# A change to a kernel

A Trainium2 kernel in raw Bass. Each change is traced through the code before it is run; then its result is given, and at the end why.

## The inputs

From the reference program:

~~~python
D_MODEL = 1024
BATCH = 1
SEQ = 256
DEPTH = 2
CHUNK = 64
N_MIXERS = 4
N_A = len(range(0, DEPTH, N_MIXERS))
N_B = len(range(1, DEPTH, N_MIXERS))
N_C = len(range(2, DEPTH, N_MIXERS))
N_D = len(range(3, DEPTH, N_MIXERS))
EPS = 1e-6
Q_BLOCK = 128
MLA_HEADS = 16
MLA_NOPE = 64
MLA_ROPE = 32
MLA_QK = MLA_NOPE + MLA_ROPE
MLA_V = 64
MLA_Q_RANK = 384
MLA_KV_RANK = 256
ROPE_BASE = 10000.0
ML_HEADS = 4
ML_QK = D_MODEL // 8
ML_V = D_MODEL // 4
GATE_CAP = 15.0
GLA_HEADS = 4
GLA_K = D_MODEL // 8
GLA_V = D_MODEL // 4
GLA_GATE_RANK = 16
GLA_TAU = 16.0
CONV_WIDTH = 31
D_FF = 4 * D_MODEL
N_A_LAYERS = DEPTH // 2
N_B_LAYERS = DEPTH - N_A_LAYERS
D_FF_2 = 2816
CONV_WIDTH_2 = 3
N_HEADS = 16
N_KV_GROUPS = 4
HEADS_PER_GROUP = N_HEADS // N_KV_GROUPS
HEAD_DIM = D_MODEL // N_HEADS
N_BRANCH = 3
CMP_BLOCK = 32
CMP_STRIDE = 16
CMP_HIDDEN = 2 * HEAD_DIM
SLC_BLOCK = 64
N_SELECT = 16
WINDOW = 512
N_BUCKETS = 32
MAX_EXACT = N_BUCKETS // 2
MAX_DISTANCE = 4096
NEG = -1e30
def setup_inputs(seed=0):
    out = dict(first_inputs(seed))
    for name, value in second_inputs(seed + 1).items():
        if name != "x":
            out[name + "_2"] = value
    return out
def setup_inputs(seed=0):
    import zlib
    import numpy as np
    out = dict(_drawn_inputs(seed))
    spreads = {}
    factors = {'norm_mix': 2.83,
     'mla_q_norm': 8.0,
     'mla_kv_norm': 8.0,
     'mla_q_gain': 8.0,
     'mla_k_gain': 8.0,
     'mlstm_head_norm': 6.938,
     'ffn1_norm_2': 8.0,
     'mix_norm_2': 3.63,
     'ffn2_norm_2': 21.486,
     'attn_q_norm_2': 27.336,
     'kv_norm_2': 26.603,
     'k_norm_2': 23.448,
     'cmp_pe_k_2': 106.845,
     'cmp_pe_v_2': 199.555,
     'rel_bias_2': 29.062}
    for name, (base, spread) in spreads.items():
        noise = np.random.default_rng([zlib.crc32(name.encode()), seed]).standard_normal(out[name].shape)
        drawn = base * np.exp(spread * noise) if base else spread * noise
        out[name] = __import__('jax').numpy.asarray(drawn.astype(out[name].dtype))
    for name, factor in factors.items():
        out[name] = (out[name] * factor).astype(out[name].dtype)
    return out
~~~

## The kernel

This version passes the check below. Parts that the changes do not touch are left out, as marked.

~~~python
from contextlib import ExitStack
import numpy as np
import concourse.bass as bass
from concourse import mybir
F32 = mybir.dt.float32
F32R = mybir.dt.float32r
ACT = mybir.ActivationFunctionType
ALU = mybir.AluOpType
AX_X = mybir.AxisListType.X
P = 128
S = 256
TB = S // P
# ... lines 13 to 21 left out
H, NOPE, ROPE, VD = 16, 64, 32, 64
QK = NOPE + ROPE
HALF = ROPE // 2
KQ, KKV = Q_RANK // P, KV_RANK // P
# ... lines 26 to 31 left out
G, HG, DH = 4, 4, 64
NC, CSTRIDE, CBLOCK = 15, 16, 32
# ... lines 34 to 66 left out
def constants():
# ... lines 68 to 71 left out
    put("blockdiag", np.kron(np.eye(2), np.ones((DH, DH))))
    put("causal", np.triu(np.ones((P, P))))
    put("select", np.kron(np.eye(MH), np.ones((1, P))))
# ... lines 75 to 82 left out
    hot[bucket, np.arange(2 * S)] = rel >= 0
    hot[BUCKETS] = np.where(rel < 0, NEG, 0.0)
    put("onehot", hot)
    freq = np.float32(10000.0) ** (-np.arange(HALF, dtype=np.float32) / np.float32(HALF))
    ang = (np.arange(S, dtype=np.float32)[:, None] * freq[None, :]).astype(np.float32)
    for name, f in (("cos", np.concatenate([np.cos(ang)] * 2, axis=1)), ("sin", np.concatenate([-np.sin(ang), np.sin(ang)], axis=1))):
        put(name, f.reshape(TB, P, ROPE).transpose(1, 0, 2).reshape(P, TB * ROPE))
    put("valid", (np.arange(S) >= CBLOCK - 1).astype(np.float32).reshape(TB, P).T)
    put("groups", np.kron(np.eye(G), np.ones((NC, 1))))
    at = CONST["onehot"]
    for tb in range(TB):
        c[QK + tb, at + tb * P:at + tb * P + 64] = 1.0
        c[QK + tb, at + S + tb * P + 64:at + S + (tb + 1) * P] = NEG
    return c
def build(nc, x_in, tiles, vecs, rows, consts, rel_bias, w1c_k, w1c_v, w2c_k, w2c_v, y_out):
    ctx = ExitStack()
    with ctx:
        def sb(name, shape, dt=F32):
            return ctx.enter_context(nc.sbuf_tensor(name, shape, dt))
        def sem(name):
            return ctx.enter_context(nc.semaphore(name))
        raw = [sb(f"raw{s}", [P, TILE]) for s in range(RING)]
        w_hi = [sb(f"w_hi{s}", [P, TILE], F32R) for s in range(RING)]
        w_lo = [sb(f"w_lo{s}", [P, TILE], F32R) for s in range(RING)]
        x = sb("x", [P, KD * S])
        scratch = sb("scratch", [P, 12 * S])
        half, fsum, sq = ([scratch[:, (4 * j + s) * S:(4 * j + s + 1) * S] for s in range(4)] for j in range(3))
        sil = [sb(f"sil{s}", [P, S]) for s in range(2)]
        vec = sb("vec", [P, N_VEC])
        row = sb("row", [P, N_ROW])
        con = sb("con", [P, N_CONST])
        ones = sb("ones", [P, P])
        eps = sb("eps", [P, 1])
        std = sb("std", [P, 64])
        rstd = sb("rstd", [P, 64])
        ssq = sb("ssq", [P, S])
        stdb = sb("stdb", [P, S])
        rb = sb("rb", [P, S])
        rs = sb("rs", [P, S])
        relb = sb("relb", [BUCKETS + 1, H])
        bias_row = sb("bias_row", [H, 2 * S])
        kT = sb("kT", [P, 4 * S])
        vtok = sb("vtok", [P, TB * 2 * G * (DH + 1) + P - DH - 1])
        kcT = sb("kcT", [P, G * NC])
        vc = sb("vc", [P, G * DH])
        sb("apart", [P, 120])
        with nc.sbuf_tensor("os", [P, KD * 2 * S], F32R) as os_:
            pass
        bias = sb("bias", [P, H * S])
        with nc.sbuf_tensor("w1c_all", [P, 2 * 16 * P], F32) as w1c_all:
            pass
        xs = sb("xs", [P, KD * 2 * S], F32R)
        sb("apart_h", [P, 128])
        with nc.sbuf_tensor("hs", [P, FF1 * 2 * S], F32R) as hs:
            pass
        arena = sb("arena", [P, FF1 * 2 * S])
        def part(at, n):
            return arena[:, at:at + n]
        psum = ctx.enter_context(nc.psum_tensor("psum", [P, 8 * BANK], F32))
        def bank(b, a=0, z=BANK, p=slice(None)):
            return psum[p, b * BANK + a:b * BANK + z]
        def const(name, a, z, p=slice(None)):
            at = CONST[name]
            return con[p, at + a:at + z]
        ident = const("ident", 0, P)
        STAT, RB = 4, 5
        tile_loaded = [sem(f"tile_loaded{s}") for s in range(RING)]
        hi_ready, lo_ready = sem("hi_ready"), sem("lo_ready")
        tile_done = sem("tile_done")
        out_read = sem("out_read")
        half_ready = sem("half_ready")
        vec_loaded, loaded = sem("vec_loaded"), sem("loaded")
        x_loaded = [sem(f"x_loaded{j}") for j in range(4)]
        n_gates = sem("n_gates")
        const_ready = sem("const_ready")
        ssq_ready = sem("ssq_ready")
        stat_done, std_ready = sem("stat_done"), sem("std_ready")
        sq_ready = sem("sq_ready")
        xhi_ready, xs_ready = sem("xhi_ready"), sem("xs_ready")
        hhi_ready, hs_ready = sem("hhi_ready"), sem("hs_ready")
# ... lines 163 to 168 stand in the diff
        head_sq, head_sum, head_std = sem("head_sq"), sem("head_sum"), sem("head_std")
        head_k, a_mask, a_rows, a_rope = sem("head_k"), sem("a_mask"), sem("a_rows"), sem("a_rope")
        cq_added = sem("cq_added")
        a_keys, pool_step = sem("a_keys"), sem("pool_step")
        a_st, a_turn, a_qkT, a_s, a_max, a_exp = (sem(f"a_{n}") for n in ("st", "turn", "qkT", "s", "max", "exp"))
        a_pT, a_pTs, a_pv, a_o = (sem(f"a_{n}") for n in ("pT", "pTs", "pv", "o"))
        o_turn = {n: sem(f"turn_{n}") for n in ("o_a", "o_m", "o_n")}
        m_gates, m_tanh, m_rows, m_at, m_cols, m_floor, m_bcd, m_st, m_logw, m_exp, m_ptd = (
            sem(f"m_{n}") for n in ("gates", "tanh", "rows", "at", "cols", "floor", "bcd", "st", "logw", "exp", "ptd"))
        m_one_, m_num, m_hd, m_sqd, m_stdd, m_gated = (sem(f"m_{n}") for n in ("one", "num", "hd", "sqd", "stdd", "gated"))
        c_loaded, c_loaded2, c_sqd, c_sum, c_std, c_bias, c_gelu, c_kc, c_kcsqd, c_kcss, c_kcstdd = (
            sem(f"c_{n}") for n in ("loaded", "loaded2", "sqd", "sum", "std", "bias", "gelu", "kc", "kcsqd", "kcss", "kcstdd"))
        c_flat_, c_swap, c_swapped = (sem(f"c_{n}") for n in ("flat", "swap", "swapped"))
        c_kn, c_kt, c_kT, c_hd, c_vcd, c_end = (sem(f"c_{n}") for n in ("kn", "kt", "kT", "hd", "vcd", "end"))
        n_gturn, n_sqd, n_sum, n_std_, n_root, n_scaled, n_turn, n_qTd, n_cs, n_clog, n_cexp, n_cTs, n_co = (
            sem(f"n_{n}") for n in ("gturn", "sqd", "sum", "std", "root", "scaled", "turn", "qTd", "cs", "clog", "cexp", "cTs", "co"))
        n_s, n_log, n_exp, n_pT, n_pTd, n_pv, n_od, n_added, n_oo = (
            sem(f"n_{n}") for n in ("s", "log", "exp", "pT", "pTd", "pv", "od", "added", "oo"))
        half0, hid0, sil0, n_half, n_hid, n_sil = {}, {}, {}, 0, 0, 0
        SCALED = ["down_0", "down_1", "out_0", "out_1", "out_2", "out_3"]
        for name, _, outs in STAGES:
            half0[name], hid0[name], sil0[name] = n_half, n_hid, n_sil
            kind = name.split("_")[0]
            if kind == "up":
                n_half += outs
            n_hid += {"up": outs, "glu": outs // 2, "cin": outs // 3}.get(kind, 0)
            n_sil += {"glu": outs // 2}.get(kind, 0)
        RES = [n for n, _, _ in STAGES if n.split("_")[0] in ("wo", "down", "out", "cout")]
        POOL_TILES = [(TILE0["uq"] + 2, TILE0["wo_a"] + RING), (TILE0["mv"] + RING, TILE0["wo_m"] + RING), (TILE0["nq"] + RING, TILE0["wo_n"] + RING)]
        DVE_TILES = [(0, POOL_TILES[0][0]), (POOL_TILES[0][1], POOL_TILES[1][0]), (POOL_TILES[1][1], POOL_TILES[2][0]), (POOL_TILES[2][1], N_TILES)]
        class Steps:
            def __init__(self):
                self.base, self.n = 0, 0
            def mark(self, ins):
                ins.then_inc(dve_step, 1)
                self.n += 1
                return self.base + self.n
        def at(t, start, n):
            return t[:, start:start + n] if isinstance(start, int) else t[:, bass.ds(start, n)]
        cqf = part(0, (KQ + KKV) * S)
        q_tok = part(2048, TB * H * QK)
        k_tok = part(2048 + 3072, TB * H * NOPE)
        v_tok = part(2048 + 5120, TB * H * (VD + 1))
        v3 = v_tok.rearrange("p (n c) -> p n c", c=VD + 1)
        o_tok = part(0, TB * H * VD)
        kr_tok = part(9248, TB * ROPE)
        ss = part(9312, 4 * H + 2)
        rope_t = [part(9408 + P * j, P) for j in range(2)]
        mscr = [part(9664 + 1024 * j, 1024) for j in range(3)]
        HEAD_SQ = [(k_tok[:, tb * 1024:(tb + 1) * 1024], NOPE, 2 * H + tb * H) for tb in range(TB)] + [(kr_tok, ROPE, 4 * H)]
        HEAD_SQ += [(q_tok[:, tb * 1536 + j * 768:tb * 1536 + (j + 1) * 768], QK, tb * H + j * 8) for j in range(2) for tb in range(TB)]
        prob = [part(9664 + 384 * j, 384) for j in range(2)]
        probT = [part(9664 + 768 + 384 * j, 384) for j in range(2)]
        q_st = [part(12736 + 768 * j, TB * 2 * QK) for j in range(2)]
        k_st = [part(12736 + 768 * j + 384, TB * 2 * QK) for j in range(2)]
        qkT = [part(14272 + 512 * j, 512) for j in range(2)]
        mx, nmx, rinv = ([part(15296 + 8 * j + 2 * u, TB) for u in range(4)] for j in range(3))
        turn_bank, score_bank = ([(OUT0["uv"] + j + k) % 4 for k in range(2)] for j in (0, 2))
        gq, gk = row[:, ROW["q_gain"]:ROW["q_gain"] + QK], row[:, ROW["k_gain"]:ROW["k_gain"] + QK]
        kr3 = kr_tok.rearrange("p (t h d) -> p t h d", t=TB, h=1)
        cos, sin = (con[:, CONST[n]:CONST[n] + TB * ROPE].rearrange("p (t d) -> p t d", t=TB) for n in ("cos", "sin"))
        def rotate(engine, then, v, heads):
            a, b = (t[:, 0:TB * heads * ROPE].rearrange("p (t h d) -> p t h d", t=TB, h=heads) for t in rope_t)
            c4, s4 = (t.unsqueeze(2).to_broadcast([P, TB, heads, ROPE]) for t in (cos, sin))
            engine.tensor_tensor(a, v, c4, ALU.mult)
            engine.tensor_tensor(b[:, :, :, 0:HALF], v[:, :, :, HALF:], s4[:, :, :, 0:HALF], ALU.mult)
            then(engine.tensor_tensor(b[:, :, :, HALF:], v[:, :, :, 0:HALF], s4[:, :, :, HALF:], ALU.mult))
            return engine.tensor_tensor(v, a, b, ALU.add)
        ASQ = part(2048, KD * S)
        def ahead(step, i, u, n):
            if not (isinstance(i, int) and 4 * i + u + n >= H):
                step(i + 1 if u + n >= 4 else i, (u + n) % 4)
        def heads_loop(engine, *steps_):
            def four(i):
                for u in range(4):
                    for step in steps_:
                        step(i, u)
            four(0)
            with engine.Fori(1, H // 4 - 1) as i:
                four(i)
# ... lines 249 to 257 left out
        m_row = [arena[0:MH, 6208 + j * S:6208 + (j + 1) * S] for j in range(8)]
# ... lines 259 to 333 left out
        def _(sp):
# ... lines 335 to 358 left out
        def _(pool):
            pool.memset(ones[:, :], 1.0).then_inc(const_ready, 1)
# ... lines 361 to 367 left out
            def stage(h, first):
                def cols(t, size):
# ... lines 370 to 374 left out
                then.n = first
                qs, ks = (t[h // 2 % 2].rearrange("p (t h d) -> p t h d", t=TB, h=2) for t in (q_st, k_st))
                rk = cols(rstd[:, 2 * H:4 * H], 1)
                gains = gq.unsqueeze(1).unsqueeze(1).to_broadcast([P, TB, 2, QK])
                pool.tensor_tensor(ks[:, :, :, 0:NOPE], cols(k_tok, NOPE), rk.to_broadcast([P, TB, 2, NOPE]), ALU.mult)
                pool.tensor_tensor(ks[:, :, :, NOPE:QK], kr3.to_broadcast([P, TB, 2, ROPE]), rk.to_broadcast([P, TB, 2, ROPE]), ALU.mult)
                then(pool.tensor_tensor(qs, cols(q_tok, QK), gains, ALU.mult))
                rotate(pool, then, qs[:, :, :, NOPE:QK], 2).then_inc(a_st, 1)
            pool.wait_ge(loaded, 16 * 3)
            for j in range(2):
                pool.tensor_copy(qkT[j][QK:QK + TB, :], const("onehot", 0, 2 * S, slice(QK, QK + TB))).then_inc(a_rows, 1)
# ... lines 386 to 423 left out
        def _(act):
# ... lines 425 to 442 left out
            def used(name, tiles_, first=0):
                for t in range(TILE0[name] + first, TILE0[name] + tiles_):
# ... lines 445 to 478 left out
            def up(name):
                t0, o0 = TILE0[name], OUT0[name]
                with act.Fori(0, FF1 // 4) as i:
                    for u in range(4):
# ... lines 483 to 488 left out
                        act.activation(at(hs, i * (8 * S) + u * 2 * S, S), fsum[b][:, :], ACT.Copy).then_inc(hhi_ready, 1)
            def glu(name, between=None):
                t0, o0 = TILE0[name], OUT0[name]
                between = between or {}
                def four(i):
                    for u in range(4):
# ... lines 495 to 498 left out
                        else:
                            act.activation(at(hs, i * (4 * S) + (u // 2) * 2 * S, S), fsum[(o0 + u) % 4][:, :],
# ... lines 501 to 509 left out
            def conv():
                name = "cin"
                t0, o0 = TILE0[name], OUT0[name]
                with act.Fori(0, KD // 4) as i:
                    for u in range(12):
                        split(t0 + u + RING, i * 3)
                        if u % 3 == 2:
                            m = u // 3
                            act.wait_ge(out_read, i * 12 + (o0 + u + 1))
                            act.activation(at(hs, i * (8 * S) + m * 2 * S, S), conv_y[m % 2], ACT.Copy).then_inc(hhi_ready, 1)
            def mla():
# ... lines 521 to 558 left out
                def turned(i, u):
                    act.wait_ge(a_turn, i * 4 + (u + 1))
                    act.activation(qkT[u % 2][0:QK, :], bank(turn_bank[u % 2], 0, 512, slice(0, QK)), ACT.Copy).then_inc(a_qkT, 1)
# ... lines 562 to 589 left out
            def mlstm():
# ... lines 591 to 599 left out
                act.activation(m_tf, m_nb, ACT.Ln, bias=ones[0:MH, 0:1]).then_inc(m_tanh, 1)
# ... lines 601 to 652 left out
            def other_rows(o):
                act.wait_ge(c_swap, o + 1)
                blk, g = c_blk[o // 2], 2 * (o % 2)
                act.activation(blk[0:DH, :, g + 1], by_step(bank(6 + o % 2, 0, S, slice(0, DH)), 0), ACT.Copy)
                act.activation(blk[DH:P, :, g], by_step(bank(6 + o % 2, 0, S, slice(DH, P)), 1), ACT.Copy).then_inc(c_swapped, 1)
# ... lines 658 to 811 left out
        def _(dve):
# ... lines 813 to 817 left out
            def take_lo(t, q=0):
# ... lines 819 to 821 left out
                if isinstance(q, int) and t + RING * q in (first for first, _ in DVE_TILES if first):
# ... lines 823 to 847 left out
            def plain(name, outs, dst, p=slice(None), lo=False, between=None):
# ... lines 849 to 856 left out
            def narrow(name, width, out_bank=None):
                b = OUT0[name] % 4
                dve.wait_ge(tile_done, TILE0[name] + 1)
                dve.tensor_copy(fsum[b][0:width, :], bank(out_bank or b, 0, S, slice(0, width))).then_inc(out_read, 1)
# ... lines 861 to 922 left out
            def h_lo(name, src, chunk, count):
                dve.wait_ge(hhi_ready, count)
                dve.tensor_tensor(at(hs, chunk + S, S), src, hi_of(at(hs, chunk, S)), ALU.subtract).then_inc(hs_ready, 1)
# ... lines 926 to 998 left out
            def mla():
# ... lines 1000 to 1008 left out
                first, second = (ASQ[:, 0:2 * KQ * S].rearrange("p (k s) -> p k s", s=KQ * S)[:, :, n * S:(n + 1) * S] for n in range(2))
                then(dve.tensor_tensor(first, first, second, ALU.add))
# ... lines 1011 to 1015 left out
                def head_sums(n):
                    src, d, first = HEAD_SQ[n]
                    w = src.shape[-1]
                    dve.wait_ge(head_sq, n + 1)
                    dve.tensor_reduce(ss[:, first:first + w // d], mscr[n % 3][:, 0:w].rearrange("p (n d) -> p n d", d=d), AX_X, ALU.add)\
# ... lines 1021 to 1043 left out
                dve.tensor_scalar(bias_row[:, :], bank(6, 0, 2 * S, slice(0, H)), -1.0, None, ALU.mult).then_inc(bias_done, 1)
# ... lines 1045 to 1079 left out
                def outputs(i, u):
# ... lines 1081 to 1083 left out
                    first = i * (4 * VD) + u * VD
                    o = o3[:, :, first:first + VD] if isinstance(i, int) else o3[:, :, bass.ds(first, VD)]
# ... lines 1086 to 1101 left out
            def mlstm():
# ... lines 1103 to 1105 left out
                for o, (dst, b) in enumerate(((m_ti, "b_i"), (m_tf, "b_f"))):
                    k = OUT0["mgate"] + o
                    dve.wait_ge(tile_done, TILE0["mgate"] + o + 1)
                    dve.tensor_tensor(dst, bank(k % 4, 0, S, slice(0, MH)), rb[0:MH, :], ALU.mult).then_inc(out_read, 1)
# ... lines 1110 to 1187 left out
            def nsa_kv():
# ... lines 1189 to 1206 left out
                for o in range(4):
# ... lines 1208 to 1212 left out
                    for e, own in enumerate((g, g + 1)):
                        rows = slice(e * DH, (e + 1) * DH)
# ... lines 1215 to 1237 left out
            def compressed():
# ... lines 1239 to 1244 left out
                for e in range(2):
                    rows = slice(e * DH, (e + 1) * DH)
# ... lines 1247 to 1252 left out
                dve.tensor_tensor(vc[0:n, :].rearrange("p (g d) -> p g d", g=G),
                                  bank(7, 0, DH, slice(0, n)).unsqueeze(1).to_broadcast([n, G, DH]),
                                  const("groups", 0, G, slice(0, n)).unsqueeze(2).to_broadcast([n, G, DH]), ALU.mult).then_inc(c_end, 1)
            def nsa():
# ... lines 1257 to 1281 left out
                def compressed_logits(g):
                    views = [(cl3[tb][:, 8 * g:8 * g + 8, 0:c], c, first) for tb, (c, first) in enumerate(((NC0, 9), (NC, 1)))]
                    for tb, (cl, c, first) in enumerate(views):
                        raw_ = bank(n_bank[tb], SIDE, BANK).rearrange("p (j x) -> p j x", j=4)[:, :, 0:2 * NC]
                        ins = dve.tensor_tensor(cl.rearrange("p (j e) c -> p j e c", e=2),
                                                raw_.rearrange("p j (e c) -> p j e c", e=2)[:, :, :, 0:c],
                                                b4[:, 8 * g:8 * g + 8, first:first + c, CSTRIDE - 1].rearrange("p (j e) c -> p j e c", e=2),
                                                ALU.add)
                    then(ins)
                    for tb, (cl, c, _) in enumerate(views):
                        ins = dve.tensor_reduce(cmx3[:, tb, 8 * g:8 * g + 8], cl, AX_X, ALU.min)
                    then(ins)
                    for tb, (cl, c, _) in enumerate(views):
# ... lines 1295 to 1299 left out
                def compressed_scales(g):
                    dve.wait_ge(n_cexp, 2 * g + 2)
                    mine = slice(8 * g, 8 * g + 8)
                    for tb, c in enumerate((NC0, NC)):
                        ins = dve.tensor_reduce(crs3[:, tb, mine], cl3[tb][:, mine, 0:c], AX_X, ALU.add)
                    then(ins)
                    then(dve.reciprocal(crs3[:, :, mine], crs3[:, :, mine]))
                    then(dve.tensor_tensor(csc3[:, :, mine], crs3[:, :, mine], gate4[:, :, mine, 0], ALU.mult))
                    valid = const("valid", 0, TB).unsqueeze(2).to_broadcast([P, TB, 8])
                    then(dve.tensor_tensor(csc3[:, :, mine], csc3[:, :, mine], valid, ALU.mult))
                def compressed_outputs(g, tb):
                    if g:
                        dve.wait_ge(n_oo, 4)
                    src = psum[:, 0:4 * BANK].rearrange("p (b c) -> p b c", b=4)[:, :, SIDE:].rearrange("p b (e d) -> p b e d", e=2)
                    dve.tensor_tensor(n_oc[:, tb * 512:(tb + 1) * 512].rearrange("p (b e d) -> p b e d", b=4, e=2), src,
                                      csc3[:, tb, 8 * g:8 * g + 8].rearrange("p (b e) -> p b e", b=4).unsqueeze(3).to_broadcast([P, 4, 2, DH]),
                                      ALU.mult).then_inc(n_co, 1)
                def logits(k, e):
                    h = 2 * k + e
                    dve.wait_ge(n_s, h + 1)
                    if k >= 2:
                        dve.wait_ge(n_exp, h - 3)
                    for tb, (a, z) in enumerate([(0, P), (P, 3 * P)]):
                        table = bias[:, h * S + (P if tb == 0 else 0):(h + 1) * S]
                        for br in range(2):
                            m = 2 * tb + br
                            ins = dve.tensor_tensor_reduce(out=n_l[h % 4][:, br * 384 + a:br * 384 + z], in0=bank(n_bank[2 * e + br], a, z), in1=table,
                                                           scale=1.0, scalar=3.0e38, op0=ALU.add, op1=ALU.min,
                                                           accum_out=n_mn[h % 4][:, m:m + 1])
                    ins.then_inc(n_log, 1)
                def outputs(k, e):
                    h = 2 * k + e
                    dve.wait_ge(n_pv, h + 1)
                    pv = bank(6 + e).rearrange("p (n c) -> p n c", c=P)
                    ri, sc = n_ri[h % 4], n_sc[h % 4]
                    then(dve.reciprocal(ri.unsqueeze(2), pv[:, :, DH:DH + 1]))
                    then(dve.tensor_tensor(sc.rearrange("p (t b) -> p t b", b=2), ri.rearrange("p (t b) -> p t b", b=2),
                                           gate4[:, :, h, 1:3], ALU.mult))
                    if h >= 4:
                        dve.wait_ge(n_added, h - 3)
                    dve.tensor_tensor(n_br[h % 4].rearrange("p (n d) -> p n d", d=DH), pv[:, :, 0:DH],
                                      sc.unsqueeze(2).to_broadcast([P, 4, DH]), ALU.mult).then_inc(n_od, 1)
                dve.tensor_scalar(n_nr, rstd[:, 0:TB], -1.0, None, ALU.mult).then_inc(n_root, 1)
                then(dve.tensor_scalar(n_nr8, rstd[:, 0:TB], -DH ** -0.5, None, ALU.mult))
                dve.memset(n_cl[0], 0.0)
                dve.memset(n_cpT, 0.0)
                evacuate(0)
                query_sums(0)
                query_scales(0)
                dve.wait_ge(bias_in, 16 * (P // COPIES))
                evacuate(1)
                logits(0, 0)
                query_sums(1)
                narrow("ngate", 3 * H, 6)
                dve.wait_ge(n_cs, TB)
                compressed_logits(0)
                logits(0, 1)
                query_scales(1)
                for k in range(PAIRS):
                    if k + 1 < PAIRS:
                        logits(k + 1, 0)
                        dve.wait_ge(n_s, 2 * k + 4)
                        g, step = divmod(k + 1, 4)
                        if step == 0:
                            compressed_logits(g)
                        if step == 1:
                            compressed_turned(g)
                        if step >= 2:
                            compressed_outputs(g, step - 2)
                    if k:
                        outputs(k - 1, 0)
                    if k + 1 < PAIRS:
                        logits(k + 1, 1)
                    if k:
                        outputs(k - 1, 1)
                    if k == 0:
                        gates()
                    if k % 4 == 0:
                        compressed_scales(k // 4)
                out_lo("o_n", range(2))
# ... lines 1380 to 1385 stand in the diff
                rest_x(lo_part(xs, k), x[:, k * S:(k + 1) * S], vec[:, g:g + 1], hi_part(xs, k), k + 1)
                if k == 1:
                    take_lo(0)
            take_lo(1)
            def squares(chunks, others, out=None):
                a, b = (ASQ[:, r[0] * S:r[1] * S] for r in (chunks, others))
                return dve.tensor_tensor(a if out is None else out, a, b, ALU.add)
            dve.wait_ge(sq_ready, 4)
            then(squares((0, 2), (2, 4)))
            take_lo(2)
            dve.wait_ge(sq_ready, KD)
            then(squares((4, 6), (6, 8)))
            then(squares((0, 2), (4, 6)))
            squares((0, 1), (1, 2), ssq[:, :]).then_inc(ssq_ready, KD + 1)
            take_lo(3)
            take_lo(4)
            norm("mix_0")
            mla()
            residual_one("wo_a")
            norm("ffn_0")
            up("up_0")
            residual("down_0", 4)
            norm("mix_1")
            mlstm()
            residual_one("wo_m")
            norm("ffn_1")
            up("up_1")
            residual("down_1", 4)
            norm("pre_0")
            glu("glu_0")
            residual("out_0", FF2_TILES)
            norm("mid_0")
            conv()
            residual_one("cout")
            norm("post_0")
            glu("glu_1")
            residual("out_1", FF2_TILES)
            norm("kvn")
            nsa_kv()
            glu("glu_2", {0: keys, 6: keys_turned, 11: compression_bias, 17: compressed})
            residual("out_2", FF2_TILES)
            norm("mid_1")
            nsa()
            residual_one("wo_n")
            norm("post_1")
            glu("glu_3")
            residual("out_3", FF2_TILES)
        @block.tensor
        def _(pe):
            def odd_matmul(b=7):
                pe.matmul(bank(b, 448, 508), const("blockdiag", 0, P), ones[:, 0:60], start=True, stop=True)
            def narrow_product(out_bank, lhs, k, src, first, last, inside=None):
                s, c = lhs
                x_hi, x_lo = src[:, k * 2 * S:k * 2 * S + S], src[:, k * 2 * S + S:(k + 1) * 2 * S]
                out = bank(out_bank, 0, S)
                pe.matmul(out, w_hi[s][:, c:c + P], x_hi, start=first, stop=False)
                pe.matmul(out, w_hi[s][:, c:c + P], x_lo, start=False, stop=False)
                if inside:
                    inside()
                return pe.matmul(out, w_lo[s][:, c:c + P], x_hi, start=False, stop=last)
            def sums(name):
                if name == "cq":
                    pe.wait_ge(cq_added, 1)
                    for tb in range(TB):
                        for k, col in ((0, 4), (KQ, 6)):
                            ins = pe.matmul(bank(STAT, col + tb, col + tb + 1), ASQ[:, k * S + tb * P:k * S + (tb + 1) * P], ones[:, 0:1],
                                            start=True, stop=True)
                else:
                    pe.wait_ge(ssq_ready, SSQ0[name] + KD + 1)
                    if name == "mix_0":
                        pe.wait_ge(const_ready, 3)
                    if name in TO_ROWS:
                        ins = pe.matmul(bank(RB, 0, S), ones[:, :], ssq[:, :], start=True, stop=True)
                    if name in TO_COLUMNS:
                        for tb in range(TB):
                            ins = pe.matmul(bank(STAT, tb, tb + 1), ssq[:, tb * P:(tb + 1) * P], ones[:, 0:1], start=True, stop=True)
                ins.then_inc(stat_done, 1)
            def feature(name, outs, xs_name, src=xs, norm_=None, between=None, norm_at=0, odd=False):
                between = between or {}
                t0, o0 = TILE0[name], OUT0[name]
# ... lines 1466 to 1561 left out
            def turn_narrow(name, width):
                pe.wait_ge(out_read, OUT0[name] + 1)
                f = fsum[OUT0[name] % 4][0:width, :]
                for tb in range(TB):
                    ins = pe.transpose(bank(7, tb * width, (tb + 1) * width), f[:, tb * P:(tb + 1) * P], const("ident", 0, width, slice(0, width)))
# ... lines 1567 to 1579 left out
            def mla():
# ... lines 1581 to 1584 left out
                pe.matmul(bank(6, 0, 2 * S, slice(0, H)), relb[:, :], const("onehot", 0, 2 * S, slice(0, BUCKETS + 1)), start=True, stop=True)\
# ... lines 1586 to 1589 left out
                def turn(i, u):
# ... lines 1591 to 1594 left out
                    for n, src in enumerate((q_st, k_st)):
                        src = src[u // 2].rearrange("p (t h d) -> p t h d", t=TB, h=2)
                        for tb in range(TB):
                            at_ = (n * TB + tb) * P
                            ins = pe.transpose(bank(turn_bank[u % 2], at_, at_ + P, slice(0, QK)), src[:, tb, u % 2, :], ident)
# ... lines 1600 to 1632 left out
                warm(8, 6)
# ... lines 1634 to 1647 left out
            def mlstm():
# ... lines 1649 to 1655 left out
                def scores(h):
                    if h >= 2:
                        pe.wait_ge(m_logw, h - 1)
                    pe.matmul(bank(4 + h % 2, 0, S), const("select", h * P, (h + 1) * P, slice(0, MH)), m_ng, start=True, stop=True)\
# ... lines 1660 to 1711 left out
            def compressed():
# ... lines 1713 to 1717 left out
                pe.matmul(bank(7, 0, DH, slice(0, G * NC)), c_hid[1], w2c[1][:, 0:DH], start=True, stop=True).then_inc(c_vcd, 1)
# ... lines 1719 to 1721 left out
            def nsa():
# ... lines 1723 to 1731 left out
                def compressed_scores(g):
                    for j in range(4):
                        for tb in range(TB):
                            at_ = (4 * g + j) * S + tb * P
                            ins = pe.matmul(bank(n_bank[tb], SIDE + j * 32, SIDE + j * 32 + 2 * NC), n_qTa[:, at_:at_ + P],
# ... lines 1737 to 1739 left out
                def compressed_turn(g):
                    pe.wait_ge(n_cexp, 2 * g + 2)
                    for tb in range(TB):
                        for j in range(2):
                            cols = (2 * g + j) * G * NC
                            pe.transpose(bank(2 * tb + j, SIDE, BANK, slice(0, G * NC)), n_cl[tb][:, cols:cols + G * NC], ident)
# ... lines 1746 to 1750 left out
                def score(k, e, br, q0, q1, k1, at_):
                    rows = slice(e * DH, (e + 1) * DH)
                    key0 = (br * 2 + k % 2) * S
                    return pe.matmul(bank(n_bank[2 * e + br], at_, at_ + k1), n_qTa[rows, k * S + q0:k * S + q1],
# ... lines 1755 to 1765 left out
                    if step >= 2:
                        compressed_values(g, step - 2)
                    for block in BLOCKS:
                        for e in range(2):
                            ins = score(k, e, *block)
                            if block == BLOCKS[-1]:
                                ins.then_inc(n_s, 1)
                def turn_probs(k, e):
                    h = 2 * k + e
                    pe.wait_ge(n_exp, h + 1)
                    for br in range(2):
                        if h:
                            pe.wait_ge(n_pTd, 2 * h + br - 1)
                        if h == 4:
                            pe.wait_ge(n_qTd, 4)
                        for n in range(3):
                            col = br * 384 + n * P
                            ins = pe.transpose(bank(4 + br, n * P, (n + 1) * P), n_p[e][:, col:col + P], ident)
                        ins.then_inc(n_pT, 1)
                def values(k, e):
                    h, w = 2 * k + e, (2 * k + e) % G
                    pe.wait_ge(n_pTd, 2 * h + 2)
                    if k:
                        pe.wait_ge(n_od, h - 1)
                    if h == 1:
                        pe.wait_ge(n_gates, 1)
                    for tb, blocks in enumerate((((0, 0),), ((1, 0), (2, 1)))):
                        for br in range(2):
                            at_ = (2 * tb + br) * P
                            for n, (block, sb_) in enumerate(blocks):
                                first_v = ((sb_ * 2 + br) * G + w) * (DH + 1)
                                ins = pe.matmul(bank(6 + e, at_, at_ + P), n_pTs[h % 4][:, br * 384 + block * P:br * 384 + (block + 1) * P],
                                                vtok[:, first_v:first_v + P], start=n == 0, stop=n == len(blocks) - 1)
                    ins.then_inc(n_pv, 1)
                def first_scores(e):
                    for block in BLOCKS:
                        ins = score(0, e, *block)
                    ins.then_inc(n_s, 1)
                def gate_product():
                    t = TILE0["ngate"]
                    pe.wait_ge(lo_ready, t + 1)
                    for k in range(KD):
                        ins = narrow_product(6, (t % RING, k * P), k, xs, k == 0, k == KD - 1)
                    ins.then_inc(tile_done, 1)
                token_major("nq", 2, KD, xs_name="mid_1", norm_="mid_1", between={13: lambda: turn_queries(0)})
                pe.wait_ge(c_end, 2)
                pe.wait_ge(n_qTd, 2)
                first_scores(0)
                gate_product()
                pe.wait_ge(out_read, OUT0["nq"] + 4)
                pe.wait_ge(n_log, 1)
                compressed_scores(0)
                first_scores(1)
                turn_narrow("ngate", 3 * H).then_inc(n_gturn, 1)
                for k in range(PAIRS):
                    if k == 0:
                        turn_probs(0, 0)
                    if k == 1:
                        values(0, 0)
                    if k + 1 < PAIRS:
                        scores(k + 1)
                    if k == 2:
                        turn_queries(1)
                        values(1, 0)
                    if k:
                        turn_probs(k, 0)
                    if k > 2:
                        values(k - 1, 0)
                    if k == PAIRS - 1:
                        pe.wait_ge(n_log, H)
                        turn_outputs("o_n", no_tok, (n_oo, 1), range(2))
                    if k == 2:
                        values(1, 1)
                    turn_probs(k, 1)
                    if k not in (0, 2):
                        values(k - 1, 1)
                values(PAIRS - 1, 0)
                values(PAIRS - 1, 1)
                turn_outputs("o_n", no_tok, (n_oo, 1), range(2, 4))
            def turn_others(name, src, ready):
# ... lines 1846 to 1856 stand in the diff
            residual("down_0", FF1 // BLK, FF1, hs, after(hs_ready, hid0["up_0"]))
            mlstm()
            residual_one("wo_m", os_, after(xs_ready, XS0["o_m"]),
                         {3: lambda: turn_outputs("o_m", m_h, (m_gated, 2), [4, 5, 6]),
                          4: lambda: turn_outputs("o_m", m_h, (m_gated, 2), [7])})
            feature("up_1", FF1, "ffn_1", norm_="ffn_1", odd=True)
            residual("down_1", FF1 // BLK, FF1, hs, after(hs_ready, hid0["up_1"]))
            feature("glu_0", 2 * FF2, "pre_0", norm_="pre_0", odd=True)
            residual("out_0", FF2_TILES, FF2, hs, after(hs_ready, hid0["glu_0"]))
            feature("cin", 3 * KD, "mid_0", norm_="mid_0", odd=True)
            residual_one("cout", hs, after(hs_ready, hid0["cin"]), odds=False)
            feature("glu_1", 2 * FF2, "post_0", norm_="post_0", odd=True)
            residual("out_1", FF2_TILES, FF2, hs, after(hs_ready, hid0["glu_1"]))
            nsa_kv()
            feature("glu_2", 2 * FF2, "pre_1", os_, between={2: lambda: swap_rows(3), 6: keys_turned, 10: compress, 13: compressed, 15: compressed_sums})
            residual("out_2", FF2_TILES, FF2, hs, after(hs_ready, hid0["glu_2"]))
            nsa()
            residual_one("wo_n", os_, after(xs_ready, XS0["o_n"]), {c: lambda c=c: turn_outputs("o_n", no_tok, (n_oo, 1), [c + 4]) for c in range(KD - 4)})
            feature("glu_3", 2 * FF2, "post_1", norm_="post_1", odd=True)
            residual("out_3", FF2_TILES, FF2, hs, after(hs_ready, hid0["glu_3"]))
def feature_tiles(w):
    k, m = w.shape[0] // P, w.shape[1] // P
    per = -(-k // BLK)
    out = np.zeros((m, P, per * BLK, P), np.float32)
    out[:, :, :k] = w.reshape(k, P, m, P).transpose(2, 1, 0, 3)
    return out.reshape(m, P, per, TILE).transpose(0, 2, 1, 3).reshape(m * per, P, TILE)
def token_tiles(w):
    k, g = w.shape[0] // P, w.shape[1] // 512
    out = np.zeros((-(-k * g // 2) * 2, P, 512), np.float32)
    out[:k * g] = w.reshape(k, P, g, 512).transpose(2, 0, 1, 3).reshape(k * g, P, 512)
    return out.reshape(-1, 2, P, 512).transpose(0, 2, 1, 3).reshape(-1, P, TILE)
def by_rows(w):
    return np.ascontiguousarray(w.reshape(-1, P, w.shape[1]).transpose(1, 0, 2).reshape(P, -1))
def narrow_tile(w):
    out = np.zeros((P, KD, P), np.float32)
    out[:, :, :w.shape[1]] = w.reshape(KD, P, -1).transpose(1, 0, 2)
    return out.reshape(1, P, TILE)
def interleave(*ws):
    k = ws[0].shape[0]
    return np.stack([w.reshape(k, -1, P) for w in ws], axis=2).reshape(k, -1)
_OUT = ((D, S), "float32")
def kernel(**inputs):
    import concourse.bacc as bacc
    from concourse.bass_utils import run_bass_kernel_spmd
    a = {n: np.asarray(v) for n, v in inputs.items()}
    heads = np.array([g * HG + hg for hg in range(HG) for g in range(G)])
    w_ukv = a["mla_w_ukv"][0].reshape(KV_RANK, H, NOPE + VD)
    w_dkv = a["mla_w_dkv"][0]
    m_in, w_if = a["mlstm_w_in"][0], a["mlstm_w_if"][0]
    mqk = 2 * MH * MQK
    kv = a["w_kv_2"].reshape(D, 3, 2, G, DH)
    wq = a["attn_w_q_2"][0]
    glu, out, mlp1, mlp2 = {}, {}, a["ffn_w1"], a["ffn_w2"]
    for n, (which, layer) in enumerate((("ffn1", 0), ("ffn2", 0), ("ffn1", 1), ("ffn2", 1))):
        w = a[f"{which}_w_in_2"][layer]
        glu[n] = feature_tiles(interleave(w[:, :FF2 * P], w[:, FF2 * P:]))
        out[n] = feature_tiles(a[f"{which}_w_out_2"][layer])
    w_cin = a["conv_w_in_2"][0]
    stream = [
        feature_tiles(a["mla_w_dq"][0]), feature_tiles(w_dkv[:, :KV_RANK]), narrow_tile(w_dkv[:, KV_RANK:]),
        token_tiles(w_ukv[:, :, :NOPE].reshape(KV_RANK, -1)), token_tiles(a["mla_w_uq"][0]),
        token_tiles(w_ukv[:, :, NOPE:].reshape(KV_RANK, -1)), feature_tiles(a["mla_w_o"][0]),
        feature_tiles(mlp1[0]), feature_tiles(mlp2[0]),
        narrow_tile(w_if[:, :MH]), narrow_tile(w_if[:, MH:]), feature_tiles(m_in[:, :mqk]),
        token_tiles(m_in[:, mqk:mqk + MH * MV]), token_tiles(m_in[:, mqk + MH * MV:]), feature_tiles(a["mlstm_w_o"][0]),
        feature_tiles(mlp1[1]), feature_tiles(mlp2[1]),
        glu[0], out[0], feature_tiles(interleave(w_cin[:, D:2 * D], w_cin[:, 2 * D:], w_cin[:, :D])),
        feature_tiles(a["conv_w_out_2"][0]), glu[1], out[1],
        token_tiles(kv[:, 1:, :, :, :].transpose(0, 2, 1, 3, 4).reshape(D, -1)),
        feature_tiles(kv[:, 0].reshape(D, -1)), glu[2], out[2],
        token_tiles(wq[:, :H * DH].reshape(D, H, DH)[:, heads].reshape(D, -1)),
        narrow_tile(wq[:, H * DH:].reshape(D, H, 3)[:, heads].reshape(D, -1)),
        feature_tiles(a["attn_w_o_2"][0].reshape(H, DH, D)[heads].reshape(D, D)), glu[3], out[3],
    ]
    tiles = np.concatenate(stream)
    assert tiles.shape[0] == N_TILES
    vecs = np.zeros((P, N_VEC), np.float32)
    def put(name, v):
        v = v.reshape(-1, min(P, v.shape[-1])).T
        vecs[:v.shape[0], VEC[name]:VEC[name] + v.shape[1]] = v
# ... lines 1937 to 1958 left out
~~~

## The check

Each version is built for the chip and then run in the instruction-level simulator with its race detector on. The run must end, and the outputs must be finite and agree with the reference within bounds. A version can fail by a data race, a semaphore race, a deadlock, NaN or inf, wrong values, a read of memory that it has not written, or a refusal by the build. The simulator fills memory that was never written with NaN and refuses most reads of bytes that still belong to an earlier tile.

## Change 1, to the kernel above

~~~diff
--- before.py
+++ after.py
@@ -163,6 +163,7 @@
         sil_ready, sil_scaled = sem("sil_ready"), sem("sil_scaled")
         x_ready = sem("x_ready")
         dve_step = sem("dve_step")
+        filler_ready = sem("filler_ready")
         stored = sem("stored")
         row_ready = sem("row_ready")
         bias_done, bias_out, bias_in = sem("bias_done"), sem("bias_out"), sem("bias_in")
@@ -1380,6 +1381,7 @@
                 outputs(PAIRS - 1, 0)
                 outputs(PAIRS - 1, 1)
                 out_lo("o_n", range(2, KD))
+            dve.memset(hs[:, 5120:6144].bitcast(F32), 0.0).then_inc(filler_ready, 1)
             dve.wait_ge(vec_loaded, 16)
             for k in range(KD):
                 g = VEC["mix_0"] + k
@@ -1846,11 +1848,34 @@
                 return {c: lambda c=c: turn_outputs(name, src, ready, [c + 3]) for c in range(KD - 3)}
             def after(event, first):
                 return lambda c: (event, first + c + 1)
+            def odd_matmul_of(t, b=6):
+                pe.matmul(bank(b, 448, 508), t[:, :], t[:, 0:60], start=True, stop=True)
             def warm(n, b=7):
                 for _ in range(n):
                     pe.matmul(bank(b, 0, P), ones[:, :], ones[:, :], start=True, stop=True)
             pe.wait_ge(const_ready, 1)
-            warm(24)
+            warm(12)
+            pe.wait_ge(filler_ready, 1)
+            first = 5136
+            def filler(n, gap, cols=P, width=S, at_=0):
+                w0, m0 = first + at_, first + 256 + at_ + gap
+                for _ in range(n):
+                    pe.matmul(bank(7, 0, width, slice(0, cols)), hs[:, w0:w0 + cols], hs[:, m0:m0 + width], start=True, stop=True)
+            for gap in range(0, P, 16):
+                filler(9, gap)
+                odd_matmul_of(ones)
+                filler(9, gap)
+            for gap in range(0, P, 16):
+                filler(7, gap, width=2 * S)
+                odd_matmul_of(ones)
+                filler(7, gap, width=2 * S)
+            for gap in range(0, P, 32):
+                for _ in range(4):
+                    filler(1, gap, width=2 * S)
+                    filler(1, gap)
+            filler(9, 80, cols=64)
+            filler(7, 80, cols=64, width=2 * S)
+            filler(9, 80, cols=96)
             mla()
             residual_one("wo_a", os_, after(xs_ready, XS0["o_a"]), {0: lambda: turn_outputs("o_a", o_tok, (a_o, H - 1), [6]), 1: lambda: turn_outputs("o_a", o_tok, (a_o, H), [7])})
             feature("up_0", FF1, "ffn_0", norm_="ffn_0", odd=True)
~~~

### Trace

1. Hunks in order.
 - Hunk 1 adds one semaphore, `filler_ready`.
 - Hunk 2 adds a VectorE memset of `hs[:, 5120:6144].bitcast(F32)` to 0.0, incrementing `filler_ready` by 1, ahead of `dve.wait_ge(vec_loaded, 16)`.
 - Hunk 3 adds on TensorE the helper `odd_matmul_of` (PSUM bank 6, columns 448 to 508). It cuts `warm(24)` to `warm(12)` on bank 7, adds a wait on `filler_ready`, binds `first = 5136`, and defines `filler`, which reads `hs` and writes bank 7. Three loops of calls and three further `filler` calls follow, before `mla()`.

2. The semaphore. Writer: the memset alone, `.then_inc(filler_ready, 1)`. Waiter: `pe.wait_ge(filler_ready, 1)` alone. Value 0 goes to 1 once and is never cleared in a printed line. One increment can meet the wait, so there is no ambiguity about which. The printed names come to roughly 113 semaphores plus RING tile semaphores, against the 256 on the core, of which some are reserved, so one more name is no concern.

3. Can TensorE hang at the wait? The memset stands in the body of the VectorE function at the level of `dve.wait_ge(vec_loaded, 16)`, after the end of the nested `nsa` definition, and before that first printed wait. Lines 813 to 817 are left out, but the printed lines around them are function definitions. The memset itself waits on nothing, and TensorE's earlier wait `const_ready, 1` is met by `pool.memset(ones[:, :], 1.0)`, the first GpSimd instruction. Neither depends on TensorE. No cycle forms.

4. Extents of the filler reads. `w0 = 5136`, and the widest stationary operand is 128 columns: 5136 to 5264. `m0 = 5136 + 256 + gap = 5392 + gap`.
 - First trip, gap 0, width 256: 5392 to 5648.
 - Middle trip, gap 64, width 512: 5456 to 5968.
 - Last trip, gap 112, width 512: 5504 to 6016.
 - The loop stepping by 32 ends at gap 96: 5488 to 6000.
 - The tail calls with gap 80 end at 5984.
 All lie inside 5120 to 6144, and the tensor has `FF1 * 2 * S` columns with FF1 = 4096 / 128 = 32, so 16384. Every byte read was zeroed by the memset, which `filler_ready` orders. No NaN fill is reached.

5. What else owns those bytes? `hs` is allocated in a `with` whose body is `pass`, then `arena` with the same shape and 4-byte elements follows, so column n of `hs` is column n of `arena`. Which arena views fall in 5120 to 6144?
 - `k_tok = part(2048 + 3072, 2048)`: 5120 to 7168, a hit (its first token block).
 - `q_tok` is 2048 to 5120; it ends exactly where the memset begins.
 - `ASQ` is 2048 to 4096, `cqf` 0 to 1280, `v_tok` starts at 7168, `kr_tok` at 9248, `mscr` at 9664. None of these hits.
 - `m_row` starts at 6208 and belongs to a later stage.
 So, for these views, the question is whether any writer of `k_tok` can run while the filler reads or before the memset lands.

6. Writers of `k_tok`. It holds the key projection, produced by the token-tile product of `w_ukv`, whose matmuls belong to the tile stream issued from `mla()`, after the filler on the TensorE queue. The evacuating lines are left out; data for them exists only once those products finish. The Trainium skill states that MATMULs start and complete in program order, so a completion increment on a later product implies the filler matmuls have finished reading. The memset precedes the filler through `filler_ready`, so it precedes the evacuation transitively. A write of `k_tok` before the product has nothing to write. The squares that the early norm puts into the arena go to `ASQ`, columns 2048 to 4096, which the memset does not touch. The overlap is closed by TensorE order.

7. Later users of `hs` proper, such as `up("up_0")` writing `at(hs, ...)`, run after `mla`, and on the same queue ordering the filler is long complete. The zero values are overwritten before use: in those stages TensorE reads `hs` chunks only behind `hs_ready`, counted by chunk, and VectorE's `h_lo` reads them behind `hhi_ready`.

8. PSUM. Filler writes `bank(7, 0, width, slice(0, cols))`: up to 512 fp32 columns, exactly one 2 KiB bank, partitions 0 to 64, 96 or 128. `odd_matmul_of` writes bank 6, columns 448 to 508, 60 wide, within 512. All use `start=True`, so each clears and overwrites, and nothing accumulates on zero or stale bits. Does any other engine touch banks 6 or 7 then? The first printed use of bank 6 is the bias product in TensorE's `mla`, whose VectorE reader takes `bank(6, 0, 2 * S, slice(0, H))`; that product itself starts over at columns 0 to 512. Bank 7 held the old `warm(24)` in the same place in the program. Readers of either bank consume products issued after the filler, so no bank collision arises. All writes are full 128-row contractions starting at partition 0, so different row tiles do not meet in one bank.

9. Operand legality. Filler multiplies F32R by F32R, the same pairing as `w_hi` with `xs` in `narrow_product`. Stationary widths 64, 96 and 128 and moving widths 256 and 512 are within 128 and 512. `odd_matmul_of(ones)` multiplies F32 by F32 as `odd_matmul` does. Starts are element-aligned. The memset is SBUF-only on VectorE, 4-byte elements.

10. Could the build object to F32R bytes written under an F32 view? The memset writes through `.bitcast(F32)`, while the other printed writers of `hs` write the F32R tensor directly. The Trainium skill does not say that an F32R operand needs an F32R producer, and zero is the same bit pattern under any rounding. This stays an open risk that the printed lines do not settle.

11. Names. `first` becomes a local of the TensorE function; `after(event, first)` and `narrow_product(..., first, ...)` have their own parameters, so neither is captured. `filler` reads `first` after it is bound. `odd_matmul_of` uses `b=6`, always given `ones`. `warm(n, b=7)` is unchanged, so `warm(8, 6)` in `mla` still resolves.

12. Weighing. Results of the filler are never read, the zeroed bytes cover all reads, and the semaphore has one setter and one waiter. The riskiest new access is the filler's read of `hs` columns that alias `k_tok`; it is closed before by `pe.wait_ge(filler_ready, 1)` and after by in-order matmul completion ahead of the key products. The remaining doubt is a builder rule on F32R producers. The forecast is a pass.

Verdict before the run: it passes the check (chance of passing: 82 in 100).

### Result

The version passed the check. It also gave the right result on a Trainium2 chip.

## Why change 1 passed

A near version read memory that it had not written, or went out of bounds:

~~~text
RuntimeError: Attempt to read data for sbuf tensor hs (id: 45) accessed memory that's potentially conflicting with
  - arena (line 101, 
~~~

From that version to this one:

~~~diff
--- before.py
+++ after.py
@@ -1382,5 +1382,5 @@
                 outputs(PAIRS - 1, 1)
                 out_lo("o_n", range(2, KD))
-            dve.memset(arena[:, 5120:6144], 0.0).then_inc(filler_ready, 1)
+            dve.memset(hs[:, 5120:6144].bitcast(F32), 0.0).then_inc(filler_ready, 1)
             dve.wait_ge(vec_loaded, 16)
             for k in range(KD):
~~~

The rule, from the message and the check's text, is that most reads through one tensor name are refused while the bytes still belong to a write under another.

The risky place is the filler's operands, `hs[:, w0:w0 + cols]` and `hs[:, m0:m0 + width]`. `hs` is opened in a `with` whose body is `pass`, so `arena`, of the same `[P, FF1 * 2 * S]` shape, is allocated over it. The reads span columns 5136 to 6016.

`dve.memset(hs[:, 5120:6144].bitcast(F32), 0.0)` covers them and writes under the name `hs`, while `pe.wait_ge(filler_ready, 1)` orders the write before the reads.

The near version differs only in writing the zeros through `arena[:, 5120:6144]`. Its columns, increment and wait were the same, and the run stopped on a read of `hs` "potentially conflicting with" `arena`. The message names that pair. So the order alone was not enough; the name in the memset is what lets the read through. `.bitcast(F32)` changes the type view and keeps the tensor.

Afterwards `k_tok`, an `arena` view of 5120 to 7168, reuses the bytes. TensorE completes matmuls in program order, a skill page states, so products issued after the filler finish after its reads; the evacuating lines are left out.

The near version on a chip: not run.

The trace in hindsight. The forecast was right. Steps 4 and 5 carried it, with read extents inside the memset and `hs` recognised as the same columns as `arena`; their numbers recount correctly, as do the 113 names of step 2. Neither step asked under which name the bytes were written, the point that separates the near version.

Step 12 credits too little where it says the aliased read "is closed before by `pe.wait_ge(filler_ready, 1)`": the wait gives the order, but the near version keeps it and is refused, so the memset through `hs` is needed as well.

The pass settles step 10's doubt: the build accepts F32R operands zeroed through an F32 view here. Step 6 rested on left-out evacuating lines for `k_tok`.

To carry over. When a change adds reads of a tensor that shares its bytes with another, check that the latest write before each read goes through the same tensor name as well as covering the bytes and being ordered before the read.
